# A change to a kernel

A Trainium2 kernel in raw Bass. Each change is traced through the code before it is run; then its result is given, and at the end why.

## The inputs

From the reference program:

~~~python
D_MODEL = 2048
BATCH = 1
SEQ = 256
DEPTH = 2
N_EVEN = (DEPTH + 1) // 2
N_ODD = DEPTH // 2
EPS = 1e-6
ROPE_BASE = 10000.0
S5_WIDTH = 512
S5_GROUP = 16
S5_GROUPS = S5_WIDTH // S5_GROUP
S5_STATE = 64
RET_HEADS = 6
RET_HEAD_DIM = 256
RET_WIDTH = RET_HEADS * RET_HEAD_DIM
RET_CHUNK = 128
EVEN_IN = S5_WIDTH + 4 * RET_WIDTH
MLA_HEADS = 16
MLA_NOPE = 128
MLA_ROPE = 64
MLA_V = 128
MLA_Q_RANK = 512
MLA_KV_RANK = 512
MLA_DOWN = MLA_Q_RANK + MLA_KV_RANK + MLA_ROPE
ATTN_BLOCK = 128
D_FF = 5632
CONV_WIDTH = 3
kernel_name = "hybrid_s5_retention_mla_convffn"
~~~

The reference program's inputs, by name, type and shape:

~~~text
x: float32 [1, 256, 2048]
ln_mix_even: float32 [1, 2048]
w_in_even: float32 [1, 2048, 6656]
s5_lambda_re: float32 [1, 32, 64]
s5_lambda_im: float32 [1, 32, 64]
s5_log_dt: float32 [1, 32]
s5_b_re: float32 [1, 32, 64, 16]
s5_b_im: float32 [1, 32, 64, 16]
s5_c_re: float32 [1, 32, 16, 64]
s5_c_im: float32 [1, 32, 16, 64]
s5_d: float32 [1, 512]
s5_glu_w: float32 [1, 512, 512]
s5_glu_b: float32 [1, 512]
ret_norm: float32 [1, 1536]
w_out_even: float32 [1, 2048, 2048]
ln_mix_odd: float32 [1, 2048]
mla_w_down: float32 [1, 2048, 1088]
mla_q_norm: float32 [1, 512]
mla_w_uq: float32 [1, 512, 3072]
mla_kv_norm: float32 [1, 512]
mla_w_ukv: float32 [1, 512, 4096]
w_out_odd: float32 [1, 2048, 2048]
ln_ffn: float32 [2, 2048]
ffn_w_up: float32 [2, 2048, 11264]
ffn_conv_w: float32 [2, 3, 11264]
ffn_conv_b: float32 [2, 11264]
ffn_w_down: float32 [2, 5632, 2048]
ln_final: float32 [2048]
~~~

## The kernel

This version passes the check below. Parts that the changes do not touch are left out, as marked.

~~~python
import math
from contextlib import ExitStack
import numpy as np
import concourse.bass as bass
from concourse import mybir
P = 128
T = 256
D = 2048
KD = D // P
S5W, S5G, S5H, S5P = 512, 32, 16, 64
RH, RD = 6, 256
MH, MN, MR, MV = 16, 128, 64, 128
RANK = 512
KR = RANK // P
DFF = 5632
FS = DFF // 256
# ... lines 17 to 22 stand in the diff
_c = 0
for _n, _w in (("g_even", KD), ("g_odd", KD), ("g_ffn", 2 * KD), ("g_fin", KD), ("ret", 2 * RH), ("d", KR),
               ("glub", KR), ("qn", KR), ("kvn", KR), ("lre", KD), ("lim", KD), ("ldt", KD)):
# ... lines 26 to 37 left out
def at(c, s=0, r=None):
    return c if r is None else r * s + c
def build(nc, A, out):
    fp32, f32r, i32 = mybir.dt.float32, mybir.dt.float32r, mybir.dt.int32
    ALU, ACT, AX = mybir.AluOpType, mybir.ActivationFunctionType, mybir.AxisListType
    ds = bass.ds
    f = lambda ap: ap.bitcast(fp32)
    ctx = ExitStack()
    with ctx:
        def sb(name, shape, dt=fp32, c=ctx):
            return c.enter_context(nc.sbuf_tensor(name, shape, dt))
        def sem(name):
            return ctx.enter_context(nc.semaphore(name))
        H = sb("H", [P, KD, T])
        XS = sb("XS", [P, KD, 2 * T], f32r)
# ... lines 53 to 57 left out
        ident = sb("ident", [P, P])
        ones = sb("ones", [P, P])
        sums = sb("sums", [P, 4, T])
        rn = sb("rn", [P, T])
        txn = sb("txn", [P, 2, 2, T])
        sq = sb("sq", [P, 2, T])
        rtok = sb("rtok", [P, 2])
        mark = sb("mark", [P, 1])
        nwt = sb("nwt", [P, 3, T])
        even = ExitStack()
        YE = sb("YE", [P, 12, 2 * T], f32r, even)
        s5o = ExitStack()
        E = sb("E", [P, 2, 2, 2, T], fp32, s5o)
        s5o.close()
        Y5 = sb("Y5", [P, KR, 2 * T], f32r, even)
        cosR = sb("cosR", [P, T], fp32, even)
        sinR = sb("sinR", [P, T], fp32, even)
        dec = sb("dec", [P, T], fp32, even)
        KRo = sb("KRo", [P, 2, T], fp32, even)
        QRo = sb("QRo", [P, 2, T], fp32, even)
        Vr = sb("Vr", [P, 2, T], fp32, even)
        Gr = sb("Gr", [P, 2, T], fp32, even)
        Pm = sb("Pm", [P, T + P], fp32, even)
        kq = sb("kq", [P, 2, T], fp32, even)
        S = sb("S", [P, 3, 2, 2, T], fp32, even)
        sB, sT1, sT2 = S[:, 0], S[:, 1], S[:, 2]
        gluw = S[:, :, :, :, :].rearrange("p a b c t -> p (a b c t)")[:, 0:KR * S5W]\
            .rearrange("p (k n) -> p k n", k=KR)
        g1 = sb("g1", [P, 2, 2, T // 2], fp32, even)
        g2 = sb("g2", [P, 2, 2, T // 2], fp32, even)
        U = sb("U", [P, KR, T], fp32, even)
        BT = sb("BT", [P, KR, 2, P], fp32, even)
        Bst = sb("Bst", [P, 2, P], fp32, even)
        Cst = sb("Cst", [P, 4, 2, 32], fp32, even)
        Ust = sb("Ust", [P, T], fp32, even)
# ... lines 93 to 99 stand in the diff
        pt = Ef[:, 0:32 * KD].rearrange("p (n c) -> p n c", c=KD)
# ... lines 101 to 106 stand in the diff
                    for g in (g1, g2))
        odd = ExitStack()
        YO = sb("YO", [P, KD, 2 * T], f32r, odd)
# ... lines 110 to 139 left out
        XF = sb("XF", [P, KD, T], fp32, ffn)
        ffn.close()
        rnb = rn[:, :].unsqueeze(1).broadcast_to([P, 2, T])
        FINAL_DVE = 5
        PS = ctx.enter_context(nc.psum_tensor("PS", [P, 8, 512], fp32))
# ... lines 145 to 151 left out
        small_in = sem("small_in")
# ... lines 153 to 170 left out
        def _(sp):
# ... lines 172 to 195 left out
            with sp.Fori(0, 12) as r:
                for i in range(4):
                    load(4 + i, 4, r, A["w_in"][ds(r * 4 + (4 + i), 1), :, :].rearrange("a p n -> p (a n)"), 2048)
# ... lines 199 to 206 left out
            with sp.Fori(0, 3) as r:
                for i in range(2):
                    load(u0 + 2 * i + 4, 4, r, A["w_uq"][ds(r * 2 + (i + 2), 1), :, :].rearrange("a p n -> p (a n)"), 1536)
                    load(u0 + 2 * i + 5, 4, r,
                         A["w_ukv"][ds(r * 2 + (i + 2), 1), :, :].rearrange("a p n -> p (a n)"), 2048)
# ... lines 212 to 226 left out
        bt_ready = sem("bt_ready")
# ... lines 228 to 230 left out
        pm_ready = sem("pm_ready")
        o_done = sem("o_done")
        osq_ready = sem("osq_ready")
# ... lines 234 to 239 stand in the diff
        yl_ready = sem("yl_ready")
        dec_in = sem("dec_in")
        cst_in = sem("cst_in")
        staged = sem("staged")
        cneg_ready = sem("cneg_ready")
        bu_done = sem("bu_done")
        bu_copied = sem("bu_copied")
        w_ready = sem("w_ready")
        z_ready = sem("z_ready")
# ... lines 249 to 253 left out
        glu_sig = sem("glu_sig")
# ... lines 255 to 292 left out
        def _(act):
# ... lines 294 to 312 left out
            def round_x(n, j, s=0, r=None):
                act.wait_ge(xt_ready, at(8 * n + j + 1, s, r))
                x = XS[:, 2 * j:2 * j + 2, :] if r is None else XS[:, ds(r * (2 * s) + 2 * j, 2), :]
                act.activation(x[:, :, 0:T], txn[:, j % 2, :, :], ACT.Copy).then_inc(xh_ready, 1)
            def root(n):
                act.wait_ge(var_ready, n + 1)
                act.activation(nwt[:, 1, :], nwt[:, 0, :], ACT.Sqrt).then_inc(sd_ready, 1)
# ... lines 320 to 323 left out
            act.dma_start(vec[:, :], A["vec"]).then_inc(small_in, 16)
            for c in range(4):
# ... lines 326 to 333 left out
                if c == 1:
                    act.dma_start(ident[:, :], A["ident"]).then_inc(small_in, 16)
                    act.dma_start(sB[:, :, :, :].rearrange("p a b t -> p (a b t)"), A["s5b"]).then_inc(even_loads, 16)
# ... lines 337 to 342 left out
            def even_head(r, h0, s5, glu=False):
                p0, e0 = 8 + 16 * h0, 2 + 4 * h0
                H_ = lambda c, s: at(c + s * h0, s, r)
                S_ = lambda c, s: at(c + s * (h0 - 1), s, r)
                def load_c():
                    if h0 > 1:
                        act.wait_ge(c_done, S_(0, 2))
                    act.dma_start(Cst[:, :, :, :].rearrange("p a b c -> p (a b c)"),
                                  A["s5c"][h0 - 1, :, :] if r is None else
                                  A["s5c"][ds(r + (h0 - 1), 1), :, :].rearrange("a p n -> p (a n)")).then_inc(cst_in, 16)
                def bu_copy(m):
# ... lines 354 to 360 stand in the diff
                act.dma_start(dec[:, :], A["dec"][h0, :, :] if r is None else
# ... lines 362 to 371 stand in the diff
                        act.wait_ge(c_done, 8)
                        act.dma_start(gluw, A["gluw"]).then_inc(gluw_in, 16)
                if h0:
                    round_y(r, h0 - 1)
                if glu:
                    act.wait_ge(y5_ready, 4)
                    act.activation(U[:, :, :], U[:, :, :], ACT.Gelu_apprx_tanh).then_inc(ge_ready, 1)
# ... lines 379 to 386 stand in the diff
                if h0 == 0:
                    act.wait_ge(bt_psum, 8)
                    for b in range(2):
                        act.activation(BT[:, 2 * b:2 * b + 2, :, :].rearrange("p a b c -> p (a b c)"),
                                       PS[:, 6 + b, :], ACT.Copy).then_inc(bt_ready, 1)
                if glu:
                    act.wait_ge(small_in, 32)
# ... lines 394 to 397 left out
                    ins.then_inc(glu_sig, 1)
                for i in range(4):
                    split(p0 + 16 + i, 16, r)
                    if i == 1:
                        act.wait_ge(o_done, H_(1, 1))
                        act.activation(sq[:, :, :], PS[:, 5, :].rearrange("p (a t) -> p a t", a=2),
                                       ACT.Square).then_inc(osq_ready, 1)
                    if glu and i == 1:
                        act.wait_ge(glu_mul, 1)
# ... lines 407 to 413 stand in the diff
                act.wait_ge(yt_ready, at(g + 1, 1, r))
                dsty = YE[:, 2 * g:2 * g + 2, 0:T] if r is None else YE[:, ds(r * 2 + 2 * g, 2), 0:T]
                act.activation(dsty, txn[:, 0, :, :], ACT.Copy).then_inc(yh_ready, 1)
# ... lines 417 to 433 left out
            def feed_forward(layer, n, p0, e0):
                for half in range(2):
# ... lines 436 to 438 left out
                    def up(r, j0, kinds, first, last=False):
# ... lines 440 to 460 left out
                        if r is None:
# ... lines 462 to 496 left out
            def csquare(j):
# ... lines 498 to 500 left out
                act.activation(txn[:, j % 2, :, :], C8[:, 2 * j:2 * j + 2, :], ACT.Square).then_inc(csq_ready, 1)
            def croot(w):
                act.wait_ge(cvar_ready, w + 1)
                act.activation(nwt[:, 1, :], nwt[:, 0, :], ACT.Sqrt).then_inc(csd_ready, 1)
# ... lines 505 to 592 left out
        def _(dve):
            V = nc.vector
            def split(p, s, r, kind="std"):
# ... lines 596 to 598 left out
                V.tensor_tensor(lo[:, p % SLOTS, 0:n], raw[:, u % SLOTS, off:off + n], f(hi[:, p % SLOTS, 0:n]),
                                ALU.subtract).then_inc(lo_ready, 1)
# ... lines 601 to 603 left out
            def add_residual(p_end, e, sp_, se, r, j0, n=None):
                dve.wait_ge(piece_done, at(p_end, sp_, r))
                b = pair(e)
                h = H[:, 2 * j0:2 * j0 + 2, :] if r is None else H[:, ds(r * 4 + 2 * j0, 2), :]
                V.tensor_tensor(h, h, PS[:, b:b + 2, 0:T], ALU.add).then_inc(bank_free, 1)
                if n == 4:
                    dve.drain()
                    if r is None and j0 == 7:
                        V.tensor_tensor(lot[:, :, :], h, h, ALU.mult).then_inc(last_sq, 1)
                    for t in range(2):
                        c = VEC["g_fin"] + 2 * j0 + t
                        ht, g, k = ((H[:, 2 * j0 + t, :], vec[:, c:c + 1], XF[:, 2 * j0 + t, :]) if r is None else
                                    (H[:, ds(r * 4 + (2 * j0 + t), 1), :].rearrange("p a t -> p (a t)"),
                                     vec[:, ds(r * 4 + c, 1)],
                                     XF[:, ds(r * 4 + (2 * j0 + t), 1), :].rearrange("p a t -> p (a t)")))
                        V.tensor_scalar(k, ht, g, None, ALU.mult)
                elif n is not None:
# ... lines 621 to 623 left out
            def x_pair(n, j, r=None):
                c = (VEC["g_even"], VEC["g_ffn"], VEC["g_odd"], VEC["g_ffn"] + KD)[n] + 2 * j
                for t in range(2):
                    if r is None:
                        h, g = H[:, 2 * j + t, :], vec[:, c + t:c + t + 1]
                    else:
                        h, g = H[:, ds(r * 4 + (2 * j + t), 1), :].rearrange("p a t -> p (a t)"), vec[:, ds(r * 4 + (c + t), 1)]
                    ins = V.tensor_scalar(txn[:, j % 2, t, :], h, g, None, ALU.mult)
                ins.then_inc(xt_ready, 1)
            def x_low(n, j, r=None):
                dve.wait_ge(xh_ready, at(8 * n + j + 1, 2, r))
                x = XS[:, 2 * j:2 * j + 2, :] if r is None else XS[:, ds(r * 4 + 2 * j, 2), :]
                V.tensor_tensor(x[:, :, T:2 * T], txn[:, j % 2, :, :], f(x[:, :, 0:T]), ALU.subtract).then_inc(xl_ready, 1)
            rn2 = rn[:, :].unsqueeze(1).broadcast_to([P, 2, T])
            def scale_banks(d, p_end, e, sp_=0, r=None):
                dve.wait_ge(piece_done, at(p_end, sp_, r))
                b = pair(e)
                V.tensor_tensor(d, PS[:, b:b + 2, 0:T], rn2, ALU.mult).then_inc(bank_free, 1)
# ... lines 642 to 654 stand in the diff
            def root(n):
                dve.wait_ge(sum_done, n + 1)
                inv_rms(PS[:, 7, 0:T], D, var_ready, sd_ready, n + 1)
# ... lines 658 to 661 left out
            def lambda_squared():
                lre, lim = (vec[:, VEC[k]:VEC[k] + KD] for k in ("lre", "lim"))
# ... lines 664 to 666 left out
                V.tensor_tensor(pt[:, 13, :], pt[:, 12, :], pt[:, 13, :], ALU.add)
                dve.drain()
                V.reciprocal(pt[:, 12, :], pt[:, 13, :])
# ... lines 670 to 672 left out
            def ts(o, a, s1, s2, o1, o2=None):
                if o2 is None:
# ... lines 675 to 681 left out
            def s5_angles():
                th, cs, sn, a, b, c = (col(i) for i in (2, 3, 4, 5, 6, 7))
                dve.wait_ge(th_ready, 1)
                ts(a, th, 2.0 / math.pi, MAGIC, ALU.mult, ALU.add)
                ts(a, a, -MAGIC, None, ALU.add)
# ... lines 687 to 693 left out
                stt(b, a, -parts[0], th, ALU.mult, ALU.add)
                for v in parts[1:]:
                    stt(b, a, -v, b, ALU.mult, ALU.add)
                tt(c, b, b, ALU.mult)
                ts(sn, c, 1.0 / 362880, None, ALU.mult)
                for k in (-5040, 120, -6):
                    stt(sn, sn, 1.0 / k, c, ALU.add, ALU.mult)
                stt(sn, sn, 1.0, b, ALU.add, ALU.mult)
# ... lines 702 to 705 left out
            def s5_phasor():
# ... lines 707 to 722 left out
                V.tensor_tensor(ph[:, 0, 1, :], e_, g_, ALU.add).then_inc(ph_ready, 1)
# ... lines 724 to 738 left out
            def s5_b():
# ... lines 740 to 747 left out
                V.tensor_tensor(o[:, 1], o[:, 1], w[:, 0], ALU.add).then_inc(bb_ready, 1)
                dve.drain()
            V.memset(ones[:, :], 1.0).then_inc(ones_set, 1)
            dve.wait_ge(small_in, 16)
# ... lines 752 to 771 left out
            def even_head(r, h0, s5, glu=False):
                p0, e0 = 8 + 16 * h0, 2 + 4 * h0
                H_ = lambda c, s: at(c + s * h0, s, r)
                S_ = lambda c, s: at(c + s * (h0 - 1), s, r)
                def rotate(d, p_end, e):
# ... lines 777 to 779 left out
                    ra, rb = txn[:, 0], txn[:, 1]
                    V.tensor_tensor(ra, PS[:, b:b + 2, 0:T], cosR[:, :].unsqueeze(1).broadcast_to([P, 2, T]), ALU.mult)
                    V.tensor_tensor(rb, PS[:, b:b + 2, 0:T], sinR[:, :].unsqueeze(1).broadcast_to([P, 2, T]),
                                    ALU.mult).then_inc(bank_free, 1)
                    dve.drain()
                    V.tensor_tensor(d[:, 0, :], ra[:, 0], rb[:, 1], ALU.subtract)
                    V.tensor_tensor(d[:, 1, :], ra[:, 1], rb[:, 0], ALU.add).then_inc(kq_ready, 1)
                def scan(k):
                    dve.wait_ge(w_ready, S_(k + 1, 2))
                    for ri in range(2):
                        for m in range(2):
                            V.tensor_tensor_scan(sT1[:, ri, m, :], magst[:, m:m + 1].broadcast_to([P, T]),
                                                 sB[:, ri, m, :], 0.0, ALU.mult, ALU.add)
                    dve.drain()
                    eb = E[:, k]
                    V.tensor_tensor(sT2, sT1, eb[:, 0:1].broadcast_to([P, 2, 2, T]), ALU.mult)
                    V.tensor_tensor(sB, sT1, eb[:, 1:2].broadcast_to([P, 2, 2, T]), ALU.mult)
                    dve.drain()
                    V.tensor_tensor(sT1[:, 0], sT2[:, 0], sB[:, 1], ALU.subtract)
                    V.tensor_tensor(sT1[:, 1], sT2[:, 1], sB[:, 0], ALU.add).then_inc(z_ready, 1)
                def y5():
                    dve.wait_ge(c_done, S_(0, 2))
                    k = h0 - 2
                    u = U[:, k, :] if r is None else U[:, ds(r + k, 1), :].rearrange("p a t -> p (a t)")
                    c = VEC["d"] + k
                    V.scalar_tensor_tensor(out=u, in0=u, scalar=vec[:, c:c + 1] if r is None else vec[:, ds(r + c, 1)],
                                           in1=PS[:, 6, 0:T], op0=ALU.mult, op1=ALU.add).then_inc(y5_ready, 1)
                for i in range(4):
                    if h0 and i == 0:
                        gate_and_variance(r, h0 - 1)
                    split(p0 + 4 + i, 16, r)
                    if h0 == 0:
# ... lines 812 to 818 stand in the diff
                if h0:
                    y_low(r, h0 - 1)
# ... lines 821 to 827 stand in the diff
                dve.wait_ge(v_ready, H_(1, 1))
                V.tensor_scalar(Vr[:, 1, :], PS[:, pair(e0 + 2) + 1, 0:T], rtok[:, 1:2], None, ALU.mult).then_inc(bank_free, 1)
                dve.wait_ge(s_done, H_(1, 1))
                dve.wait_ge(dec_in, H_(16, 16))
                V.tensor_tensor(Pm[:, 0:T], PS[:, 4, 0:T], dec[:, :], ALU.mult)
                V.tensor_tensor(Pm[:, T:T + P], PS[:, 4, T:T + P], dec[:, 0:P], ALU.mult).then_inc(pm_ready, 1)
                if glu:
                    dve.wait_ge(glu_sig, 1)
                    V.tensor_tensor(sigs, sigs, U[:, :, :], ALU.mult).then_inc(glu_mul, 1)
                for i in range(4):
                    split(p0 + 16 + i, 16, r)
                    if s5 and i == 1:
                        scan(1)
                    if glu and i == 1:
                        dve.wait_ge(glu_hi, 1)
                        V.tensor_tensor(Y5[:, :, T:2 * T], sigs, f(Y5[:, :, 0:T]), ALU.subtract).then_inc(glu_lo, 1)
# ... lines 844 to 867 stand in the diff
            with dve.Fori(0, 3) as r:
                even_head(r, 2, True)
            even_head(None, 5, False, True)
# ... lines 871 to 884 left out
            def feed_forward(layer, n, p0, e0):
                for half in range(2):
# ... lines 887 to 889 left out
                    def up(r, j0, kinds, first, last=False):
# ... lines 891 to 904 left out
                        for i in (1, 0):
                            for t in range(2):
                                V.scalar_tensor_tensor(out=cvo[:, 1, t, :], in0=apad[:, 1, t, i:T + i],
                                                       scalar=cws[:, 8 + 4 * t + i:9 + 4 * t + i], in1=cvo[:, 1, t, :],
                                                       op0=ALU.mult, op1=ALU.add)
# ... lines 910 to 919 left out
                        V.tensor_tensor(y[:, :, T:2 * T], hid[:, :, :], f(y[:, :, 0:T]), ALU.subtract).then_inc(hl_ready, 1)
# ... lines 921 to 956 left out
            def c_low(j):
                dve.wait_ge(ch_ready, j + 1)
                V.tensor_tensor(CS[:, 2 * j:2 * j + 2, T:2 * T], cn[:, j % 2, :, :], f(CS[:, 2 * j:2 * j + 2, 0:T]),
                                ALU.subtract).then_inc(cl_ready, 1)
# ... lines 961 to 1022 left out
            def attended_low(r, c0):
                dve.wait_ge(ah_ready, at(c0 + 1, 2, r))
                y = YO[:, 2 * c0:2 * c0 + 2, :] if r is None else YO[:, ds(r * 4 + 2 * c0, 2), :]
                V.tensor_tensor(y[:, :, T:2 * T], PS[:, 3, :].rearrange("p (a t) -> p a t", a=2), f(y[:, :, 0:T]),
                                ALU.subtract).then_inc(al_ready, 1)
# ... lines 1028 to 1063 left out
        def _(pool):
            G = nc.gpsimd
            def sum_squares(n, e, pairs=KD // 2):
# ... lines 1067 to 1077 left out
                G.memset(mark[:, :], 0.0).then_inc(ssq_ready, 1)
            def s5_magnitude():
# ... lines 1080 to 1092 left out
                def exp(o, z, a, b, c):
                    ts(o, z, -150.0, 130.0, ALU.max, ALU.min)
                    ts(a, o, 1.4426950408889634, MAGIC, ALU.mult, ALU.add)
                    ts(a, a, -MAGIC, None, ALU.add)
                    stt(b, a, -0.693359375, o, ALU.mult, ALU.add)
                    stt(b, a, 2.12194440e-4, b, ALU.mult, ALU.add)
                    ts(o, b, 1.0 / 5040, None, ALU.mult)
                    for k in (720, 120, 24, 6, 2, 1):
                        stt(o, o, 1.0 / k, b, ALU.add, ALU.mult)
                    ts(o, o, 1.0, None, ALU.add)
                    ts(b, a, -126.0, 127.0, ALU.max, ALU.min)
                    tt(a, a, b, ALU.subtract)
                    for e_ in (b, a):
                        ts(c, e_, 127.0, 8388608.0, ALU.add, ALU.mult)
                        G.tensor_copy(pti, c)
# ... lines 1108 to 1113 left out
                G.memset(mark[:, :], 0.0).then_inc(th_ready, 1)
            def s5_powers():
                a, b = col(20), col(21)
                pool.wait_ge(ph_ready, 1)
                for l in range(7):
                    pr, pi_ = ph[:, l, 0, :], ph[:, l, 1, :]
                    G.tensor_tensor(a, pr, pr, ALU.mult)
                    G.tensor_tensor(b, pi_, pi_, ALU.mult)
                    pool.drain()
                    G.tensor_tensor(ph[:, l + 1, 0, :], a, b, ALU.subtract)
                    pool.drain()
                    G.tensor_tensor(a, pr, pi_, ALU.mult)
                    pool.drain()
                    G.tensor_scalar(ph[:, l + 1, 1, :], a, 2.0, None, ALU.mult)
                    pool.drain()
            def double(e, n, lo_, cos_, sin_):
                pool.drain()
                c_, s_ = lo_
                G.tensor_tensor(c_, e[:, :, :, 0:n], cos_, ALU.mult)
                G.tensor_tensor(s_, e[:, :, :, 0:n], sin_, ALU.mult)
                pool.drain()
                G.tensor_tensor(e[:, 0, :, n:2 * n], c_[:, 0], s_[:, 1], ALU.subtract)
                G.tensor_tensor(e[:, 1, :, n:2 * n], c_[:, 1], s_[:, 0], ALU.add)
# ... lines 1137 to 1157 stand in the diff
                pool.wait_ge(bu_copied, at(m + 2, 4, r))
                if m:
                    pool.wait_ge(c_done, at(m // 2, 2, r))
                G.tensor_copy(magst[:, :], mag[:, m:m + 2] if r is None else mag[:, ds(r * 4 + m, 2)])
                e = E[:, k]
                G.tensor_tensor(sT1, sB, e[:, 0:1].broadcast_to([P, 2, 2, T]), ALU.mult)
                G.tensor_tensor(sT2, sB, e[:, 1:2].broadcast_to([P, 2, 2, T]), ALU.mult)
                pool.drain()
                G.tensor_tensor(sB[:, 0], sT1[:, 0], sT2[:, 1], ALU.add)
                G.tensor_tensor(sB[:, 1], sT1[:, 1], sT2[:, 0], ALU.subtract).then_inc(w_ready, 1)
            def stage(h0, r):
                if h0:
                    pool.wait_ge(bu_done, at(4 * h0, 4, r))
                if r is None:
                    G.tensor_copy(Bst[:, :, :], BT[:, h0, :, :])
                    G.tensor_copy(Ust[:, :], U[:, h0, :]).then_inc(staged, 1)
                else:
                    G.tensor_copy(Bst[:, :, :], BT[:, ds(r + h0, 1), :, :].rearrange("p a b c -> p (a b) c"))
                    G.tensor_copy(Ust[:, :], U[:, ds(r + h0, 1), :].rearrange("p a t -> p (a t)")).then_inc(staged, 1)
            def s5_chunk(h0, r):
# ... lines 1178 to 1182 left out
                G.tensor_tensor(Cst[:, :, 1, :], Cst[:, :, 1, :], minus[:, 0:1].unsqueeze(2).broadcast_to([P, 4, 32]),
# ... lines 1184 to 1186 left out
            G.memset(minus[:, :], -1.0)
            pool.wait_ge(small_in, 16)
# ... lines 1189 to 1191 left out
            pool.wait_ge(bt_ready, 2)
# ... lines 1193 to 1197 left out
            def feed_forward(layer, n, e0):
                for half in range(2):
# ... lines 1200 to 1204 left out
                    def convolve(r, j0):
# ... lines 1206 to 1209 left out
                        G.tensor_copy(cws[:, :], src).then_inc(cws_ready, 1)
# ... lines 1211 to 1221 left out
                        G.tensor_tensor(cvo[:, 0], cvo[:, 0], ctmp[:, 0], ALU.add).then_inc(cv_ready, 1)
# ... lines 1223 to 1235 left out
            for j in range(FINAL_DVE, 8):
                G.tensor_tensor(H[:, 2 * j:2 * j + 2, :], XF[:, 2 * j:2 * j + 2, :], rnb, ALU.mult).then_inc(fin_pool, 1)
        @block.tensor
        def _(pe):
            mm = nc.tensor.matmul
# ... lines 1241 to 1277 left out
            def norm_sum(n):
                pe.wait_ge(ssq_ready, n)
                mm(PS[:, 7, 0:T], ones[:, :], acc[:, 0, :], start=True, stop=False)
                ins = mm(PS[:, 7, 0:T], ones[:, :], acc[:, 1, :], start=False, stop=n < 4)
                if n == 4:
                    pe.wait_ge(last_sq, 1)
                    for t in range(2):
                        ins = mm(PS[:, 7, 0:T], ones[:, :], lot[:, t, :], start=False, stop=t == 1)
                ins.then_inc(sum_done, 1)
            def x_squares(c):
                pe.wait_ge(sq_ready, c + 1)
                for k in range(4):
                    ins = mm(PS[:, 7, 0:T], ones[:, :], (sT1, sT2)[c % 2][:, k // 2, k % 2, :], start=c == 0 and k == 0,
# ... lines 1291 to 1301 left out
            pe.wait_ge(small_in, 32)
            pe.wait_ge(bank_free, 1)
            for t in range(2):
                ins = mm(PS[:, 7, T + t:T + t + 1], rn[:, t * P:(t + 1) * P], ident[:, 0:1], start=True, stop=True)
            ins.then_inc(rt_done, 1)
            def b_transposed():
# ... lines 1308 to 1310 left out
                for k in range(KR):
                    for ri in range(2):
                        i = 2 * k + ri
                        ins = pe.transpose(PS[:, 6 + i // 4, (i % 4) * P:(i % 4 + 1) * P], ob[:, ri, k * P:(k + 1) * P],
                                           ident[:, :])
                ins.then_inc(bt_psum, 8)
            def even_head(r, h0, s5, glu=False):
# ... lines 1318 to 1354 stand in the diff
                        ins.then_inc(glu_done, 1)
                step(p0, e0, XSk, 16, 4, r, after=after_k)
                step(p0 + 4, e0 + 1, XSk, 16, 4, r, after=after_q)
                pe.wait_ge(bank_free, at(e0 + 1, 4, r))
                b = pair(e0 + 2)
                for i in range(4):
                    p = p0 + 8 + i
                    piece(p, 16, r)
                    for tt in range(2):
                        for k in range(4):
                            kk = 4 * i + k
                            xh = XS[:, kk, tt * P:(tt + 1) * P]
                            xl = XS[:, kk, T + tt * P:T + (tt + 1) * P]
                            wh, wl = hi[:, p % SLOTS, k * T:(k + 1) * T], lo[:, p % SLOTS, k * T:(k + 1) * T]
                            mm(PS[:, b + tt, 0:T], xh, wh, start=kk == 0, stop=False)
# ... lines 1370 to 1387 stand in the diff
                    ins = mm(PS[:, 4, T:T + P], KRo[:, k, P:T], QRo[:, k, P:T], start=k == 0, stop=k == 1)
                ins.then_inc(s_done, 1)
                def after_g(i):
                    if i == 1:
                        pe.wait_ge(pm_ready, H_(1, 1))
                        pe.wait_ge(v_ready, H_(1, 1))
# ... lines 1394 to 1399 stand in the diff
                                     start=False, stop=True)
# ... lines 1401 to 1410 stand in the diff
                even_head(r, 2, True)
            even_head(None, 5, False, True)
            YEk = lambda k: Y5[:, k, :] if k < KR else YE[:, k - KR, :]
# ... lines 1414 to 1420 left out
            def feed_forward(layer, n, p0, e0):
                for half in range(2):
# ... lines 1423 to 1434 left out
                    def down(i0, r):
                        pe.wait_ge(bank_free, at(ed + i0 - 1, 2, r))
                        for i in range(8):
# ... lines 1438 to 1440 left out
                            if r is None and i0 == 0 and u in (0, 2):
# ... lines 1442 to 1454 left out
                        down(2, r)
                        down(3, r)
# ... lines 1457 to 1462 stand in the diff
            feed_forward(0, 1, F0_P0, F0_E0)
            q = MD_P0
            def c_squares(j):
                pe.wait_ge(csq_ready, j + 1)
                for t in range(2):
                    ins = mm(PS[:, 6 + j // 2, 0:T], ones[:, :], txn[:, j % 2, t, :], start=j % 2 == 0 and t == 0,
                             stop=j % 2 == 1 and t == 1)
                ins.then_inc(csum_done, 1)
            for i in range(2):
# ... lines 1472 to 1476 left out
                for k in range(8):
                    kk = 8 * i + k
                    ins = project(pair(MD_E0), hi[:, pc % SLOTS, k * P:(k + 1) * P], lo[:, pc % SLOTS, k * P:(k + 1) * P],
                                  XS[:, kk, :], kk == 0, kk == KD - 1)
                ins.then_inc(piece_done, 1)
            def swap(x, bank, ready, count):
                pe.wait_ge(ready, count)
                mm(PS[:, bank, 0:T], swp[:, :], x, start=True, stop=True).then_inc(sw_done, 1)
# ... lines 1485 to 1605 left out
def kernel(**inputs):
# ... lines 1607 to 1612 left out
    def units(w, k, n):
        rows, cols = w.shape
# ... lines 1615 to 1650 left out
    for ri, n in enumerate(("re", "im")):
# ... lines 1652 to 1667 left out
~~~

## The check

Each version is built for the chip and then run in the instruction-level simulator with its race detector on. The run must end, and the outputs must be finite and agree with the reference within bounds. A version can fail by a data race, a semaphore race, a deadlock, NaN or inf, wrong values, a read of memory that it has not written, or a refusal by the build. The simulator fills memory that was never written with NaN and refuses most reads of bytes that still belong to an earlier tile.

## Change 1, to the kernel above

~~~diff
--- before.py
+++ after.py
@@ -17,6 +17,7 @@
 GS = FS // 2
 GK = 2 * GS
 EPS = 1e-6
+BU = (7, 4, 7, 5)
 MAGIC = 12582912.0
 SLOTS = 4
 VEC = {}
@@ -93,7 +94,7 @@
         ph = sb("ph", [P, 8, 2, KD], fp32, even)
         mag = sb("mag", [P, KD], fp32, even)
         minus = sb("minus", [P, 1], fp32, even)
-        phst = sb("phst", [P, 3, 2, 2], fp32, even)
+        E8 = sb("E8", [P, 2, KD, 8], fp32, even)
         magst = sb("magst", [P, 2], fp32, even)
         even.close()
         Ef = E[:, 1].rearrange("p a b t -> p (a b t)")
@@ -101,6 +102,7 @@
         col = lambda i: pt[:, i, :]
         pti = Ef[:, 32 * KD:33 * KD].bitcast(i32)
         sigs = sT2.rearrange("p a b t -> p (a b) t")
+        rdiag = sq[:, 0, :].rearrange("p (a n) -> p a n", a=2)
         acc, lot = sums[:, 0:2, :], sums[:, 2:4, :]
         E32 = sums[:, :, :].rearrange("p a t -> p (a t)").rearrange("p (a m n) -> p a m n", a=2, m=KD)
         g1m, g2m = (g[:, :, :, :].rearrange("p a b t -> p (a b t)").rearrange("p (a m n) -> p a m n", a=2, m=KD)
@@ -234,6 +236,8 @@
         osum_done = sem("osum_done")
         ovar_ready = sem("ovar_ready")
         osd_ready = sem("osd_ready")
+        diag_ready = sem("diag_ready")
+        ro_ready = sem("ro_ready")
         gs_ready = sem("gs_ready")
         yt_ready = sem("yt_ready")
         yh_ready = sem("yh_ready")
@@ -354,7 +358,7 @@
                     act.wait_ge(bu_done, S_(m + 1, 4))
                     if m % 2 == 0 and h0 - 1 + m > 0:
                         act.wait_ge(z_ready, S_(m // 2, 2))
-                    act.activation(sB[:, :, m % 2, :], PS[:, 7, :].rearrange("p (a t) -> p a t", a=2),
+                    act.activation(sB[:, :, m % 2, :], PS[:, BU[m], :].rearrange("p (a t) -> p a t", a=2),
                                    ACT.Copy).then_inc(bu_copied, 1)
                 if h0:
                     act.wait_ge(pm_ready, H_(0, 1))
@@ -362,10 +366,11 @@
                               A["dec"][ds(r + h0, 1), :, :].rearrange("a p n -> p (a n)")).then_inc(dec_in, 16)
                 for i in range(4):
                     split(p0 + 4 + i, 16, r)
+                    if s5 and i == 0:
+                        bu_copy(0)
+                        bu_copy(1)
                     if h0 and i == 0:
                         root_and_gate(r, h0 - 1)
-                    if s5 and i in (1, 2):
-                        bu_copy(i - 1)
                     if s5 and i == 2:
                         load_c()
                     if glu and i == 2:
@@ -379,8 +384,9 @@
                 splits(p0 + 8, 16, r)
                 for i in range(4):
                     split(p0 + 12 + i, 16, r)
-                    if s5 and i in (1, 2):
-                        bu_copy(i + 1)
+                    if s5 and i == 0:
+                        bu_copy(2)
+                        bu_copy(3)
                 act.wait_ge(piece_done, at(p0 + 12, 16, r))
                 act.wait_ge(bank_free, at(e0 + 2, 4, r))
                 act.activation(Vr[:, 0, :], PS[:, pair(e0 + 2), 0:T], ACT.Copy, scale=rtok[:, 0:1]).then_inc(v_ready, 1)
@@ -407,7 +413,7 @@
                         act.activation(Y5[:, :, 0:T], sigs, ACT.Copy).then_inc(glu_hi, 1)
             def root_and_gate(r, g):
                 act.wait_ge(ovar_ready, at(g + 1, 1, r))
-                act.activation(nwt[:, 1, :], nwt[:, 0, :], ACT.Sqrt).then_inc(osd_ready, 1)
+                act.activation(nwt[:, 1, 0:2], nwt[:, 0, 0:2], ACT.Sqrt).then_inc(osd_ready, 1)
                 act.wait_ge(bank_free, at(6 + 4 * g, 4, r))
                 act.activation(kq[:, :, :], Gr[:, :, :], ACT.Silu).then_inc(gs_ready, 1)
             def round_y(r, g):
@@ -642,13 +648,13 @@
             def inv_rms(psum, width, var_sem, sd_sem, count, out_=rn[:, :], tmp=nwt[:, 2, :]):
                 V.tensor_scalar(nwt[:, 0, :], psum, 1.0 / width, EPS, ALU.mult, ALU.add).then_inc(var_sem, 1)
                 dve.wait_ge(sd_sem, count)
-                newton(out_, tmp)
-            def newton(out_, tmp):
-                V.reciprocal(out_, nwt[:, 1, :])
+                newton(out_, tmp, nwt[:, 0, :], nwt[:, 1, :])
+            def newton(out_, tmp, var, sd):
+                V.reciprocal(out_, sd)
                 dve.drain()
                 V.tensor_tensor(tmp, out_, out_, ALU.mult)
                 dve.drain()
-                V.scalar_tensor_tensor(out=tmp, in0=tmp, scalar=-0.5, in1=nwt[:, 0, :], op0=ALU.mult, op1=ALU.mult)
+                V.scalar_tensor_tensor(out=tmp, in0=tmp, scalar=-0.5, in1=var, op0=ALU.mult, op1=ALU.mult)
                 dve.drain()
                 V.scalar_tensor_tensor(out=out_, in0=tmp, scalar=1.5, in1=out_, op0=ALU.add, op1=ALU.mult)
                 dve.drain()
@@ -812,7 +818,7 @@
                         (s5_angles, s5_phasor, s5_factor, s5_b)[i]()
                     if h0 and i == 0:
                         norm_head(r, h0 - 1)
-                    if h0 and i == 1:
+                    if h0 and i == 2:
                         head_output(r, h0 - 1)
                 if h0 > 1:
                     y5()
@@ -821,7 +827,7 @@
                 rotate(KRo, p0 + 4, e0)
                 for i in range(4):
                     split(p0 + 8 + i, 16, r)
-                    if s5 and i == 1:
+                    if s5 and i == 0:
                         scan(0)
                 rotate(QRo, p0 + 8, e0 + 1)
                 splits(p0 + 12, 16, r)
@@ -844,24 +850,30 @@
             def gate_and_variance(r, g):
                 scale_banks(Gr[:, :, :], 24 + 16 * g, 5 + 4 * g, 16, r)
                 dve.wait_ge(osum_done, at(g + 1, 1, r))
-                V.tensor_scalar(nwt[:, 0, :], PS[:, 4, 0:T], 1.0 / RD, EPS, ALU.mult, ALU.add).then_inc(ovar_ready, 1)
+                V.tensor_scalar(nwt[:, 0, 0:2], PS[:, 6, T:T + 2], 1.0 / RD, EPS, ALU.mult, ALU.add).then_inc(ovar_ready, 1)
             def norm_head(r, g):
                 dve.wait_ge(osd_ready, at(g + 1, 1, r))
-                newton(ro, sq[:, 0, :])
+                newton(nwt[:, 2, 0:2], nwt[:, 2, 2:4], nwt[:, 0, 0:2], nwt[:, 1, 0:2])
+                for tt_ in range(2):
+                    ins = V.tensor_scalar(rdiag[:, tt_, :], ident[:, :], nwt[:, 2, tt_:tt_ + 1], None, ALU.mult)
+                ins.then_inc(diag_ready, 1)
             def head_output(r, g):
+                dve.wait_ge(gs_ready, at(g + 1, 1, r))
                 for t in range(2):
                     c = VEC["ret"] + 2 * g + t
                     wcol = vec[:, c:c + 1] if r is None else vec[:, ds(r * 2 + c, 1)]
                     V.scalar_tensor_tensor(out=txn[:, 0, t, :], in0=PS[:, 5, t * T:(t + 1) * T], scalar=wcol,
-                                           in1=ro, op0=ALU.mult, op1=ALU.mult)
+                                           in1=kq[:, t, :], op0=ALU.mult, op1=ALU.mult)
                 dve.drain()
-                dve.wait_ge(gs_ready, at(g + 1, 1, r))
-                V.tensor_tensor(txn[:, 0, :, :], txn[:, 0, :, :], kq[:, :, :], ALU.mult).then_inc(yt_ready, 1)
+                dve.wait_ge(ro_ready, at(g + 1, 1, r))
+                V.tensor_tensor(txn[:, 0, :, :], txn[:, 0, :, :], ro.unsqueeze(1).broadcast_to([P, 2, T]),
+                                ALU.mult).then_inc(yt_ready, 1)
             def y_low(r, g):
                 dve.wait_ge(yh_ready, at(g + 1, 1, r))
                 ye = YE[:, 2 * g:2 * g + 2, :] if r is None else YE[:, ds(r * 2 + 2 * g, 2), :]
                 V.tensor_tensor(ye[:, :, T:2 * T], txn[:, 0, :, :], f(ye[:, :, 0:T]), ALU.subtract).then_inc(yl_ready, 1)
-            ro = nwt[:, 2, :]
+            ro = PS[:, 6, T:2 * T]
+            dve.wait_ge(small_in, 32)
             dve.wait_ge(rt_ready, 1)
             even_head(None, 0, False)
             even_head(None, 1, True)
@@ -1137,21 +1149,27 @@
             def first_phasors():
                 G.memset(E32[:, 0, :, 0:1], 1.0)
                 G.memset(E32[:, 1, :, 0:1], 0.0)
-                for l in range(5):
-                    n = 1 << l
+                G.memset(E8[:, 0, :, 0:1], 1.0)
+                G.memset(E8[:, 1, :, 0:1], 0.0)
+                for l in range(8):
+                    e, n = (E32, 1 << l) if l < 5 else (E8, 1 << (l - 5))
                     c, s_ = (ph[:, l, ri, :].unsqueeze(1).unsqueeze(3).broadcast_to([P, 2, KD, n]) for ri in range(2))
-                    double(E32, n, (g1m[:, :, :, 0:n], g2m[:, :, :, 0:n]), c, s_)
+                    double(e, n, (g1m[:, :, :, 0:n], g2m[:, :, :, 0:n]), c, s_)
                 pool.drain()
             def phasors(k, h0, r):
                 m = 4 * h0 + 2 * k
-                e = E[:, k]
-                pool.drain()
-                G.tensor_copy(phst[:, :, :, :], ph[:, 5:8, :, m:m + 2] if r is None else ph[:, 5:8, :, ds(r * 4 + m, 2)])
-                G.tensor_copy(e[:, :, :, 0:32], E32[:, :, m:m + 2, :] if r is None else E32[:, :, ds(r * 4 + m, 2), :])
-                for l in range(5, 8):
-                    n = 1 << l
-                    c, s_ = (phst[:, l - 5, ri, :].unsqueeze(1).unsqueeze(3).broadcast_to([P, 2, 2, n]) for ri in range(2))
-                    double(e, n, (g1[:, :, :, 0:n], g2[:, :, :, 0:n]), c, s_)
+                cols = slice(m, m + 2) if r is None else ds(r * 4 + m, 2)
+                near = [E32[:, ri, cols, :].unsqueeze(2).broadcast_to([P, 2, 8, 32]) for ri in range(2)]
+                far = [E8[:, ri, cols, :].unsqueeze(3).broadcast_to([P, 2, 8, 32]) for ri in range(2)]
+                a, b = (g[:, :, :, :].rearrange("p x y t -> p (x y t)").rearrange("p (m a b) -> p m a b", m=2, a=8)
+                        for g in (g1, g2))
+                e = E[:, k].rearrange("p r m (a b) -> p r m a b", a=8)
+                for ri in range(2):
+                    pool.drain()
+                    G.tensor_tensor(a, near[0], far[ri], ALU.mult)
+                    G.tensor_tensor(b, near[1], far[1 - ri], ALU.mult)
+                    pool.drain()
+                    G.tensor_tensor(e[:, ri], a, b, (ALU.subtract, ALU.add)[ri])
             def rotate_in(k, h0, r):
                 m = 4 * h0 + 2 * k
                 pool.drain()
@@ -1318,37 +1336,44 @@
                 p0, e0 = 8 + 16 * h0, 2 + 4 * h0
                 H_ = lambda c, s: at(c + s * h0, s, r)
                 S_ = lambda c, s: at(c + s * (h0 - 1), s, r)
-                def b_u(m):
-                    if m == 0:
+                def b_u(m0):
+                    if m0 == 0:
                         pe.wait_ge(staged, S_(1, 1))
-                    if h0 - 1 + m > 0:
-                        pe.wait_ge(bu_copied, S_(m, 4))
+                        pe.wait_ge(pm_ready, H_(0, 1))
+                    else:
+                        pe.wait_ge(yt_ready, H_(0, 1))
+                    if h0 - 1 + m0 > 0:
+                        pe.wait_ge(bu_copied, S_(m0, 4))
                     for ri in range(2):
-                        ins = mm(PS[:, 7, ri * T:(ri + 1) * T], Bst[32 * m:32 * m + 32, ri, :], Ust[32 * m:32 * m + 32, :],
-                                 start=True, stop=True)
-                    ins.then_inc(bu_done, 1)
+                        for m in (m0, m0 + 1):
+                            ins = mm(PS[:, BU[m], ri * T:(ri + 1) * T], Bst[32 * m:32 * m + 32, ri, :],
+                                     Ust[32 * m:32 * m + 32, :], start=True, stop=True)
+                    ins.then_inc(bu_done, 2)
                 def c_x(k):
                     pe.wait_ge(z_ready, S_(1, 2) if k == 0 else S_(0, 2))
                     if k == 0:
                         pe.wait_ge(cneg_ready, S_(1, 1))
                         if h0 > 1:
                             pe.wait_ge(y5_ready, S_(0, 1))
-                    for m in range(2):
-                        q = 2 * k + m
-                        for ri in range(2):
+                    for ri in range(2):
+                        for m in range(2):
+                            q = 2 * k + m
                             ins = mm(PS[32 * q:32 * q + 32, 6, 0:T], Cst[:, q, ri, :], sT1[:, ri, m, :],
                                      start=ri == 0, stop=ri == 1)
                     ins.then_inc(c_done, 1)
                 def after_k(i):
-                    if h0 > 1 and i == 2:
+                    if s5 and i == 0:
+                        b_u(0)
+                    if h0 > 1 and i == 1:
                         c_x(1)
-                    if s5 and i in (1, 2):
-                        b_u(i - 1)
+                    if h0 and i == 2:
+                        spread_norm(r, h0 - 1)
                 def after_q(i):
                     if glu and i > 1:
                         t = i - 2
                         pe.wait_ge(ge_ready, 1)
                         pe.wait_ge(gluw_in, 16)
+                        pe.wait_ge(yt_ready, 5)
                         for k in range(KR):
                             ins = mm(PS[:, 6 + t // 2, (t % 2) * T:(t % 2 + 1) * T], gluw[:, k, t * P:(t + 1) * P], U[:, k, :],
                                      start=k == 0, stop=k == KR - 1)
@@ -1370,18 +1395,17 @@
                             mm(PS[:, b + tt, 0:T], xh, wl, start=False, stop=False)
                             ins = mm(PS[:, b + tt, 0:T], xl, wh, start=False, stop=kk == KD - 1)
                     ins.then_inc(piece_done, 1)
+                    if s5 and i == 0:
+                        b_u(2)
                     if s5 and i == 1:
                         c_x(0)
-                        b_u(2)
-                    if s5 and i == 2:
-                        b_u(3)
                     if i < 2:
                         after_q(i + 4)
                     if i == 3 and h0 == 0:
                         b_transposed()
                 pe.wait_ge(kq_ready, H_(2, 2))
-                if h0:
-                    pe.wait_ge(ovar_ready, H_(0, 1))
+                if s5:
+                    pe.wait_ge(bu_copied, S_(2, 4))
                 for k in range(2):
                     mm(PS[:, 4, 0:T], KRo[:, k, 0:P], QRo[:, k, :], start=k == 0, stop=k == 1)
                 for k in range(2):
@@ -1394,6 +1418,8 @@
                         pe.wait_ge(bank_free, at(e0 + 3, 4, r))
                         if h0:
                             pe.wait_ge(yt_ready, H_(0, 1))
+                        if s5:
+                            pe.wait_ge(bu_copied, S_(4, 4))
                         for t in range(2):
                             mm(PS[:, 5, t * T:(t + 1) * T], Vr[:, 0, t * P:(t + 1) * P], Pm[:, 0:T], start=True, stop=False)
                             ins = mm(PS[:, 5, t * T + P:(t + 1) * T], Vr[:, 1, t * P:(t + 1) * P], Pm[:, T:T + P],
@@ -1401,10 +1427,21 @@
                         ins.then_inc(o_done, 1)
                     if i == 3:
                         pe.wait_ge(osq_ready, H_(1, 1))
-                        for t in range(2):
-                            ins = mm(PS[:, 4, 0:T], ones[:, :], sq[:, t, :], start=t == 0, stop=t == 1)
+                        if h0 == 0:
+                            pe.wait_ge(bt_ready, 2)
+                        if glu:
+                            pe.wait_ge(glu_sig, 1)
+                        for tt in range(2):
+                            for t in range(2):
+                                ins = mm(PS[:, 6, T + tt:T + tt + 1], sq[:, t, tt * P:(tt + 1) * P], ones[:, 0:1],
+                                         start=t == 0, stop=t == 1)
                         ins.then_inc(osum_done, 1)
                 step(p0 + 12, e0 + 3, XSk, 16, 4, r, after=after_g)
+            def spread_norm(r, g):
+                pe.wait_ge(diag_ready, at(g + 1, 1, r))
+                for tt in range(2):
+                    ins = mm(PS[:, 6, T + tt * P:T + (tt + 1) * P], ones[:, :], rdiag[:, tt, :], start=True, stop=True)
+                ins.then_inc(ro_ready, 1)
             even_head(None, 0, False)
             even_head(None, 1, True)
             with pe.Fori(0, 3) as r:
@@ -1457,6 +1494,8 @@
             def even_inputs(i):
                 if i == 0:
                     pe.wait_ge(glu_lo, 1)
+                if i == 1:
+                    spread_norm(None, 5)
                 if i in (1, 3):
                     pe.wait_ge(yl_ready, RH - (i == 1))
             out_projection(OE_P0, OE_E0, YEk, even_inputs)
~~~

### Trace

1. The hunks in order.
- `BU = (7, 4, 7, 5)`: the PSUM bank of block m.
- `phst` becomes `E8` [P,2,16,8], 1024 B against 48 B per partition. `rdiag` aliases `sq[:,0,:]`. New semaphores `diag_ready`, `ro_ready`.
- ACT: `bu_copy` reads `BU[m]`, pairs (0,1) and (2,3) move to i==0, Sqrt covers two columns.
- DVE: `newton` takes var and sd, `head_output` moves to i==2, `scan(0)` to i==0, the variance comes from `PS[:,6,T:T+2]`, `norm_head` writes `rdiag`, `ro` becomes `PS[:,6,T:2T]`.
- Pool: `E8` doubling, `phasors` as an outer product.
- PE: paired `b_u` into banks 7/4 and 7/5, `c_x` loops swapped, `spread_norm` new, square sums into bank 6 columns 256 and 257, new waits.

2. Numbers of the norm. The matmul `sq[:,t,tt*P:(tt+1)*P]` transposed times `ones[:,0:1]` gives, per token of block tt, the sum over 128 features, and t=0,1 accumulate to 256 = RD. Group tt=0 ends before tt=1 starts, so the second start clears bits of a finished group and leaves its data. `rdiag[p,tt,n] = ident[p,n]*r[p,tt]`, and ones times it gives `ro[m,tt*128+n] = r[n,tt]`, the value of token tt*128+n. The product o*w*gate*ro is the same as before.

3. Phasors. `ph[l]` is the angle 2^l. `E8` doubles with n=1,2,4 and l=5,6,7, so `E8[a]` has angle 32a. For ri=0: nr*fr − ni*fi. For ri=1: nr*fi + ni*fr. Index t = 32a+b. `g1` holds 2*2*128 = 512 = 2*8*32 elements, and `g1m` has n=16 ≥ 4. Each operand has three free dims. `E8` column 0 is memset before the drain that opens `double`. The values are right.

4. `c_x` interleaving. Outputs go to partitions 32q..32q+31. The Trainium skill, page "PSUM — Partial Sum Buffer", states that a first matmul clears bits only over its bank and the quadrants it writes, and that groups in different quadrants are independent. q=2k and 2k+1 are different quadrants, so the groups do not disturb each other. `c_x` clears bits over columns T..2T as well, but no group is open there at that point in PE order.

5. `bu_copy` counts. `bu_done` jumps by 2. Head 1: `S_(c,4)=c`. `bu_copy(0)` waits ≥1 and `bu_copy(1)` ≥2, both met by the one jump to 2. `b_u(2)` waits `bu_copied` ≥2, so the jump to 4 cannot come before both copies. Head 2 (r=0) waits 5, 6 then 7, 8, and r=2 waits 13 to 16. Each threshold has one possible increment.

6. Row tiles in one bank. `b_u(0)` puts rows 0-31 in bank 7 and rows 32-63 in bank 4. `b_u(2)` puts rows 64-95 in 7 and rows 96-127 in 5. Concurrent tiles have separate banks. The two writers of bank 7 are separated by `bu_copied` ≥ `S_(m0,4)`.

7. Bank 4. Does `b_u(0)` overwrite scores still being read? It waits `pm_ready` ≥ h0, raised by the previous head's second `Pm` product. The scores then wait `bu_copied` ≥ `S_(2,4)`. The removed `ovar_ready` wait guarded sums that no longer live in bank 4. Both directions are ordered.

8. Bank 5. `b_u(2)` waits `yt_ready` ≥ h0, raised at the end of `head_output`, after a drain behind the bank 5 reads. ACT's Square of bank 5 precedes `osq_ready`, waited earlier on PE. The o matmuls wait `bu_copied` ≥ `S_(4,4)`, which covers the copy of m=3.

9. Bank 6, the crowded one. Can PE write it while DVE reads it?
- DVE's variance read precedes `ovar_ready`, then `osd_ready`, `diag_ready`, `spread_norm`: ordered.
- `c_x(1)` of head h runs at after_k(1) and waits `z_ready` from `scan(1)` of head h−1. DVE's variance read in head h at i==0 comes after that scan. `step` is left out, but piece p0+1 needs `lo` from `split(p0+1)`, which DVE issues in head h−1 as `split(p0+16+1)`, before the read. So `piece` does not hold `c_x(1)` behind the read through `lo_ready`.
- Is anything else between them? In PE order: osum matmuls of head h−1 (end of piece p0−1), piece p0, `b_u(0)`, piece p0+1, `c_x(1)`. The waits are `staged`, `pm_ready` ≥h0, `bu_copied` ≥ 4(h0−1), `z_ready` ≥ 2(h0−1). All are raised in head h−1 or by Pool.
- `bank_free` in `step(p0,e0)`: the V step prints `bank_free ≥ e0+1` for e0+2, so the rule is e−1. For e0 that is 1+4h0. With h0=2 it is 9. DVE's increments: 2 before head 0, then K, Q, V give 3, 4, 5, and G gives 6 (ACT waits `6+4g`). Head 1 gives 7, 8, 9, with G at 10. So 9 is head 1's V scaling, earlier than `gate_and_variance`, whose `scale_banks` itself precedes the variance read.

10. Following it through for h0=2. PE raises `osum_done` to 2. DVE waits for `piece_done` ≥ 40 and `osum_done` ≥ 2, then reads `PS[:,6,256:258]` on all 128 partitions. PE goes on through pieces 40 and 41 and issues `c_x(1)` into `PS[64:128,6,0:256]`. No printed wait of PE depends on `ovar_ready` or later DVE work before this point. The bytes are disjoint, but bank 6 and quadrants 2 and 3 are shared. The PSUM page states that a TensorE write and a VectorE read of one bank and quadrant collide even on disjoint columns. The two accesses are unordered.

11. Could the hidden `piece` close it? It waits for the weights of piece 41, whose splits were issued in head 1. A prefetching wait is not shown, and its lines are left out. The first DVE increment after the read is `ovar_ready`, then `lo_ready` of piece 44, needed only by step Q.

12. Remaining places in bank 6. `head_output` reads `ro` after `ro_ready`, which follows `c_x(1)` in PE order. `c_x(0)` follows `b_u(2)`, which waited `yt_ready`. `y5` precedes `c_x(0)` through `y5_ready`. The GLU matmuls wait `yt_ready` ≥5. Head 0's osum waits `bt_ready` ≥2 and head 5's waits `glu_sig`. Other osum writes follow `pm_ready`, raised after `head_output` and `y5`.

13. `rdiag` against `sq`. DVE writes it after `osum_done`, so PE has finished reading `sq`. The next Square waits `o_done`, later than `spread_norm` on PE. For g=5, `spread_norm(None,5)` sits in `even_inputs(1)` ahead of `yl_ready` ≥6 at i==3. The wait ≥5 at i==1 is already met. DVE's tail is not printed. `ident` is covered by `small_in` ≥32.

14. Deadlock. ACT's `bu_copy(0)` waits `z_ready` of the previous head and `b_u(0)`, which needs nothing from the current head. `scan(0)` follows `split(p0+8)` and needs Pool's rotation, fed by copies 0 and 1. `head_output` follows `split(p0+6)` and needs no piece later than p0+2. `bu_copy(2)` follows `split(p0+12)` and needs piece p0+8, `yt_ready` and `scan(0)`, all earlier. No cycle appears.

15. Weighing. Values, counts and space growth hold. One pair stays open: `c_x(1)` writing bank 6 against DVE's variance read of bank 6, first at h0=2. The order is missing on every schedule, although in time the read probably finishes two pieces earlier. A check that works by bytes or by real overlap would let it through. The forecast is a bank conflict reported as a data race.

Verdict before the run: it fails with a data race (chance of passing: 42 in 100).

### Result

The version failed with a data race.

~~~text
PsumBankConflict: PSUM bank conflict (core 0): PE WRITE(PS) and the earlier DVE READ(PS) both use PSUM bank 6, partitions 64-95, and nothing orders them: the earlier instruction is DVE instruction #185 and engine PE is only synchronized with DVE instructions through #181.
Prior Instruction I-3216 : DVE TensorScalarPtr wait:S[osum_done]>=R[DVE_tmp_3213] out=[dt.float32@nwt_set:[[768, 128], [1, 2]]] in=[dt.float32@PS_set+3328:[[4096, 128], [1, 2]], 0.00390625, 0.000001] op0=AluOpType.mult reverse0=False op1=AluOpType.add reverse1=False apply_transpose=False is_tensor_scalar_addr=False is_scalar_tensor_tensor=False is_tensor_tensor_scan=False negate_second_output=False  update:S[ovar_ready]++1
Current Instruction I-7357 :  PE Matmult wait:S[z_ready]>=R[PE_tmp_7354] out=[dt.float32@PS_set+265216:[[4096, 32], [1, 256]]] in=[dt.float32@S_set+1024:[[3072, 128], [1, 256]], dt.float32@Cst_set+128:[[256, 128], [1, 32]]] start_tensor_calc=True stop_tensor_calc=False tile_size=(128, 32) tile_position=(0, 64) 
~~~

## Trying a fix

Steps 9 and 10 found it: the message's DVE read at `PS_set+3328`, updating `ovar_ready`, is the variance read of bank 6; the PE write at `+265216`, partitions 64-95, is q=2 of `c_x(1)`. A repair needs `ovar_ready` ≥ `H_(0, 1)` before those matmuls.

~~~diff
--- before.py
+++ after.py
@@ -1356,4 +1356,6 @@
                         if h0 > 1:
                             pe.wait_ge(y5_ready, S_(0, 1))
+                    else:
+                        pe.wait_ge(ovar_ready, H_(0, 1))
                     for ri in range(2):
                         for m in range(2):
~~~

The count is h0 + r, the increment that the variance read of the previous head raises, so the read ends before bank 6 is written. The next increment follows later PE sums. That read needs only pieces before p0 and `osum_done`, so no cycle arises. `spread_norm` precedes `y5` through `ro_ready`, and the other bank 6 writes keep their waits. The left-out tail of DVE, which handles g=5, remains the main risk. Chance of passing: 80 in 100.

The patched version passed the check.

The pass confirms that the wait on `ovar_ready` orders `c_x(1)` behind the variance read and that the run ends; the patched version was not run on a chip. It cures the fault, giving up the freedom of `c_x(1)` to run beside that read and the `scale_banks` ahead of it. That the left-out DVE tail handles g=5 is an inference from `spread_norm(None, 5)`. The printed lines show no other place to mend.

## Why change 1 failed

The deciding rule is in the Trainium skill, page "PSUM — Partial Sum Buffer": a TensorE write and a VectorE read of one bank and quadrant collide even on disjoint columns. Before the change the variance read was in bank 4, where the score matmuls waited for `ovar_ready`, and `c_x(1)` wrote bank 6. On a chip, an overlap in time raises a collision error and can corrupt the variance; whether the two overlap there is not run.

The trace in hindsight. Steps 9 and 10 decided it and hold: they named the pair that the message reports. Step 9's `bank_free` rule of e−1 and the count of 2 before head 0 were inferred from printed waits, since `step` is left out. Step 11 rested on the unprinted `piece`, and step 13 on DVE's unprinted tail. The message settles step 11: no hidden wait covers the read. It also settles step 15's doubt: this check works by bank, partitions and ordering, not by bytes or real overlap. The trace named no second fault, and the patched version showed none.

To carry over. When a PSUM result moves to free columns of a bank already in use, list every TensorE, VectorE and ScalarE access to that bank and quadrant. For each two on different engines, find the chain of semaphores, direct or through another engine, that makes the later one wait until the earlier one has completed. Disjoint columns give no protection.
